# A change to a kernel

A Trainium2 kernel in raw Bass. Each change is traced through the code before it is run; then its result is given, and at the end why.

## The inputs

From the reference program:

~~~python
D_MODEL = 1024
BATCH = 1
SEQ = 1024
DEPTH = 1
N_BRANCH = 4
HEADS = 4
BRANCH_WIDTH = D_MODEL // 4
HEAD_DV = BRANCH_WIDTH // HEADS
RET_DK = HEAD_DV // 2
GLA_DK = HEAD_DV // 2
HGRN_DK = HEAD_DV
RWKV_N = HEAD_DV
RWKV_W_LORA = 64
RWKV_A_LORA = 64
RWKV_G_LORA = 128
GLA_GATE_LORA = 16
GLA_GATE_TEMP = 16.0
CHUNK = 64
RET_ROPE_BASE = 10000.0
RWKV_DECAY_SCALE = 0.6065306597126334
D_FF = 2816
FFN_CONV_WIDTH = 3
PLE_DIM = 256
LN_EPS = 1e-5
HEAD_EPS = 1e-6
RWKV_GN_EPS = 64e-5
ALPHA = (2.0 * DEPTH) ** 0.25
BETA = (8.0 * DEPTH) ** -0.25
RET_COLS = (HEADS * RET_DK, HEADS * RET_DK, BRANCH_WIDTH, BRANCH_WIDTH)
RWKV_COLS = (BRANCH_WIDTH, BRANCH_WIDTH, BRANCH_WIDTH, RWKV_W_LORA, RWKV_A_LORA, RWKV_G_LORA)
GLA_COLS = (HEADS * GLA_DK, HEADS * GLA_DK, BRANCH_WIDTH, GLA_GATE_LORA, BRANCH_WIDTH)
HGRN_COLS = (HEADS * HGRN_DK, HEADS * HGRN_DK, BRANCH_WIDTH, BRANCH_WIDTH)
N_IN = sum(GROUP_COLS)
_first_inputs = first_inputs
HEAD_DIM = 64
BLK = 128
def setup_inputs(seed=0):
    out = dict(first_inputs(seed))
    for name, value in second_inputs(seed + 1).items():
        if name != "x":
            out[name + "_2"] = value
    return out
def setup_inputs(seed=0):
    import zlib
    import numpy as np
    out = dict(_drawn_inputs(seed))
    spreads = {}
    factors = {'norm_mix_g_2': 8.0, 'pool_scale_2': 3.346, 'norm_mlp_g_2': 5.903}
    for name, (base, spread) in spreads.items():
        noise = np.random.default_rng([zlib.crc32(name.encode()), seed]).standard_normal(out[name].shape)
        drawn = base * np.exp(spread * noise) if base else spread * noise
        out[name] = jnp.asarray(drawn.astype(out[name].dtype))
    for name, factor in factors.items():
        out[name] = (out[name] * factor).astype(out[name].dtype)
    return out
~~~

## The kernel

This version passes the check below. Parts that the changes do not touch are left out, as marked.

~~~python
from contextlib import ExitStack
import concourse.bass as bass
import numpy as np
from concourse import mybir
F32 = mybir.dt.float32
F32R = mybir.dt.float32r
I32 = mybir.dt.int32
ACT = mybir.ActivationFunctionType
ALU = mybir.AluOpType
AX = mybir.AxisListType.X
P = 128
T = 1024
D = 1024
KT = D // P
# ... lines 15 to 21 left out
RET0, RWKV0, GLA0, HGRN0, GATE0 = 0, 768, 1792, 2576, 3600
# ... lines 23 to 25 left out
PG = 96
BASE = 16512
KB = 1024
OFF_XH, OFF_XL, OFF_A, OFF_WR, OFF_WH, OFF_WL, OFF_S = (
# ... lines 30 to 32 left out
OFF_TAIL = OFF_LOW + 8 * KB
# ... lines 34 to 62 left out
class Core:
    def __init__(self, nc):
        self.nc = nc
        at = nc.alloc_sbuf_tensor_at
        self.xh = at("x_hi", [P, KT, T], F32R, offset=OFF_XH)
        self.xl = at("x_lo", [P, KT, T], F32R, offset=OFF_XL)
# ... lines 69 to 73 left out
        self.stat, self.square = self.gate[:, 0, :], self.gate[:, 1, :]
        self.ps = nc.alloc_psum_tensor("psum", [P, 8, 512], F32)
    def slot(self, s):
# ... lines 77 to 83 stand in the diff
        self.lo = lo if isinstance(lo, tuple) else (lo, lo)
class Strips:
    def __init__(self, core, sig, runs, fetched=False, ahead=None):
        self.c, self.sig, self.runs, self.fetched, self.ahead = core, sig, runs, fetched, ahead
        self.turns = [sum(r.n for r in runs[:i]) for i in range(len(runs) + 1)]
    def load(self, sp):
        for run, base in zip(self.runs, self.turns):
# ... lines 91 to 102 left out
        if self.ahead:
            done, run = self.turns[-1], self.ahead
# ... lines 105 to 115 left out
    def _turns(self, eng, n, base, turn, peel=False, last=None):
        first = 1 if peel else 0
# ... lines 118 to 125 left out
    def split_hi(self, act, g, s, run, warm=True):
# ... lines 127 to 129 left out
        act.activation(self.c.wh[0:run.rows[s], s, 0:run.nk[s], 0:run.m],
                       self.c.wr[0:run.rows[s], s, 0:run.nk[s], 0:run.m], ACT.Copy).then_inc(self.sig[f"w_hi{s}"], 1)
    def split_lo(self, pool, g, s, run):
        pool.wait_ge(self.sig[f"w_hi{s}"], g + 1)
        pool.tensor_tensor(self.c.wl[0:run.rows[s], s, 0:run.nk[s], 0:run.m],
                           self.c.wr[0:run.rows[s], s, 0:run.nk[s], 0:run.m],
                           self.c.wh[0:run.rows[s], s, 0:run.nk[s], 0:run.m].bitcast(F32), ALU.subtract
                           ).then_inc(self.sig[f"w_lo{s}"], 1)
    def follow(self, eng, split, out, before=None, ahead=True):
        def first():
            if split:
                for s in range(2):
                    split(eng, 0, s, self.runs[0], False)
        if before:
            before(first)
        else:
            first()
        for r, (run, base) in enumerate(zip(self.runs, self.turns)):
            after = self.runs[r + 1] if r + 1 < len(self.runs) else None
            ahead_of = self.ahead if r + 1 == len(self.runs) and ahead else None
            def turn(j, g, warm, run=run, r=r):
                for s in range(2):
                    if split:
                        split(eng, g + 1, s, run, True)
                    if out:
                        out(r, j, g, s)
            def last(j, g, run=run, r=r, after=after, ahead_of=ahead_of):
                for s in range(2):
                    if split and after is not None:
                        split(eng, g + 1, s, after, True)
                    if split and ahead_of is not None and s == 0:
                        split(eng, g + 1, s, ahead_of, True)
                    if out:
                        out(r, j, g, s)
            self._turns(eng, run.n, base, turn, last=last)
    def hi_split(self, act, g, s, run, warm):
        if self.fetched and not warm and s == 0:
            act.sem_inc(self.sig["w_hi0"], 1)
            return
        self.split_hi(act, g, s, run, warm)
# ... lines 170 to 174 left out
    def products(self, pe):
        wh, wl = self.c.wh, self.c.wl
        for run, base in zip(self.runs, self.turns):
            for sem, value in run.ready:
                pe.wait_ge(sem, value)
            def turn(j, g, warm, run=run):
                for s in range(2):
                    pe.wait_ge(self.sig[f"w_lo{s}"], g + 1)
# ... lines 183 to 188 stand in the diff
                        for n, (w, x) in enumerate(((wh, run.hi[s]), (wh, run.lo[s]), (wl, run.hi[s]))):
                            for h in range(2):
                                last = pe.matmul(self.c.ps[0:run.m, 2 * s + h, :], w[0:run.rows[s], s, k, 0:run.m],
# ... lines 192 to 195 left out
def col_strip(w, first, i, rows=D, row0=0, part=P, width=P):
    v = w[row0:row0 + rows, :].rearrange("(k p) n -> p k n", p=part)
    if isinstance(i, int):
        return v[:, :, first + i * width:first + i * width + width]
    return v[:, :, bass.ds(i * width + first, width)]
def flat(ap):
    return ap.rearrange("p a b -> p (a b)")
def at(buf, i):
    if isinstance(i, int):
        return buf[:, i, :]
    return flat(buf[:, bass.ds(i, 1), :])
def colat(buf, i):
# ... lines 208 to 218 stand in the diff
        self.nconst = 48 if self.centre else 32
    def dst(self, k):
        return self.core.a[:, k, :] if self.keep else self.y[:, k % 2, :]
    def lo(self, k):
        return self.sig[f"x_lo{k % 2}"], k // 2 + 1
    def sync(self, sp):
        sig, a = self.sig, self.core.a
# ... lines 226 to 228 left out
        sp.dma_start(self.one[:, :], self.ones).then_inc(sig["norm_consts"], 16)
# ... lines 230 to 232 left out
    def sync_end(self, sp):
        sig = self.sig
        if self.spill is not None:
            sp.dma_start(self.spill.rearrange("(k p) t -> p k t", p=P), self.core.a[:, :, :]).then_inc(sig["spilled"], 16)
            sp.wait_ge(sig["spilled"], 16)
        if self.out is not None:
            for k in range(KT):
                sp.wait_ge(sig["affine"], k + 1)
# ... lines 241 to 243 left out
    def tensor(self, pe):
        sig, ps, a, one = self.sig, self.core.ps, self.core.a, self.one
        pe.wait_ge(sig["norm_consts"], self.nconst)
        if self.centre:
# ... lines 248 to 255 left out
            last.then_inc(sig["mean"], 1)
        if self.summed and not self.centre:
            for h in range(2):
                last = pe.matmul(ps[:, 2 + h, :], one[:, :], self.core.stat[:, 512 * h:512 * h + 512],
# ... lines 260 to 283 stand in the diff
            act.wait_ge(sig["scaled"], k + 1)
            if self.centre:
                act.activation(dst, dst, ACT.Identity, bias=self.bcol[:, k:k + 1], scale=self.wc[:, k:k + 1]
# ... lines 287 to 292 stand in the diff
    def lo_part(self, eng, k):
        eng.wait_ge(self.sig["x_hi"], k + 1)
        eng.tensor_tensor(self.core.xl[:, k, :], self.dst(k), self.core.xh[:, k, :].bitcast(F32), ALU.subtract
                          ).then_inc(self.lo(k)[0], 1)
    def vector(self, dve):
        sig, core, a = self.sig, self.core, self.core.a
        dve.memset(self.epst[:, :], self.eps_value).then_inc(sig["norm_eps"], 1)
        if self.centre:
            dve.wait_ge(sig["mean"], 1)
# ... lines 302 to 306 left out
        for k in range(KT):
            if self.centre:
                dve.wait_ge(sig["centred"], k + 1)
            if not self.keep and k >= 2:
                if self.out is None:
                    dve.wait_ge(*self.lo(k - 2))
                else:
                    dve.wait_ge(sig[f"stored{k - 2}"], 16)
            dve.tensor_tensor(self.dst(k), a[:, k, :], self.rstd[:, :], ALU.mult).then_inc(sig["scaled"], 1)
# ... lines 316 to 322 stand in the diff
class TileSums:
    def __init__(self, core, sig, squares):
        self.core, self.sig, self.squares = core, sig, squares
    def start(self, pool):
        pool.memset(self.core.stat, 0.0).then_inc(self.sig["tile_summed"], 1)
    def scalar(self, act, j, g, s):
        if self.squares:
            act.wait_ge(self.sig[f"out{s}"], g + 1)
            act.wait_ge(self.sig["tile_summed"], j * 2 + (s + 1))
            act.activation(self.core.square, at(self.core.a, j * 2 + s), ACT.Square).then_inc(self.sig["tile_squared"], 1)
    def gpsimd(self, pool, j, g, s):
        if self.squares:
            pool.wait_ge(self.sig["tile_squared"], j * 2 + (s + 1))
            x = self.core.square
        else:
            pool.wait_ge(self.sig[f"out{s}"], g + 1)
            x = at(self.core.a, j * 2 + s)
        pool.wait_ge(self.sig["tile_summed"], j * 2 + (s + 1))
        pool.tensor_tensor(self.core.stat, self.core.stat, x, ALU.add).then_inc(self.sig["tile_summed"], 1)
def norm_phase(nc, core, name, *args, **more):
    with ExitStack() as ctx:
        sig = ctx.enter_context(Signals(nc, name))
        norm = Norm(core, sig, Space(nc, name, (OFF_S, END)), *args, **more)
        block = ctx.enter_context(nc.Block())
        @block.sync
        def _(sp):
            norm.sync(sp)
            norm.sync_end(sp)
        @block.tensor
        def _(pe):
            norm.tensor(pe)
        @block.scalar
        def _(act):
            norm.scalar(act, lambda: None)
        @block.vector
        def _(dve):
            norm.vector(dve)
        @block.gpsimd
        def _(pool):
            norm.gpsimd(pool, lambda: None)
# ... lines 363 to 366 left out
def mix_out_phase(nc, core, name, w, residual=None):
# ... lines 368 to 370 left out
    with ExitStack() as ctx:
        sig = ctx.enter_context(Signals(nc, name))
        st = Strips(core, sig, [Run(KT // 2, lambda j, s: col_strip(w, s * P, j * 2), lambda k: mh[:, k, :],
# ... lines 374 to 380 left out
        def _(act):
            act.activation(mh[:, 0, :], a[:, 0, :], ACT.Copy).then_inc(sig["m_hi"], 1)
            def before(first):
# ... lines 384 to 387 left out
            def residual_in():
              if residual is not None:
                act.wait_ge(sig["m_lo"], KT)
                act.dma_start(a[:, :, :], residual.rearrange("(k p) t -> p k t", p=P)).then_inc(sig["residual"], 16)
# ... lines 392 to 400 left out
        def _(dve):
# ... lines 402 to 405 left out
            if residual is None:
                for k in range(KT):
# ... lines 408 to 411 left out
                    dve.scalar_tensor_tensor(out=a[:, k, :], in0=core.xh[:, k, :].bitcast(F32), scalar=ALPHA,
                                             in1=a[:, k, :], op0=ALU.mult, op1=ALU.add).then_inc(sig["x"], 1)
                dve.wait_ge(sig["x"], KT)
            else:
                dve.wait_ge(sig["residual"], 16)
            def out(r, j, g, s):
                dve.wait_ge(sig[f"mm{s}"], g + 1)
# ... lines 419 to 431 stand in the diff
    if p_in is not None:
        raw, ph, pl = mem("p", [P, 2, T]), mem("p_hi", [P, 2, T], F32R), mem("p_lo", [P, 2, T], F32R)
    with ExitStack() as ctx:
        sig = ctx.enter_context(Signals(nc, name))
        norm = Norm(core, sig, mem, *norm_args, summed=True) if norm_args else None
# ... lines 437 to 444 stand in the diff
        def _(sp):
            if norm:
                norm.sync(sp)
            if p_in is not None:
                sp.dma_start(raw[:, :, :], p_in.rearrange("(k p) t -> p k t", p=P)).then_inc(sig["p"], 16)
            st.load(sp)
# ... lines 451 to 463 stand in the diff
                    if isinstance(g, int) and g == 0:
                        pass
                    else:
                        act.wait_ge(sig["added"], g)
                    act.activation(gate[:, :], core.slot(0), ACT.Sigmoid).then_inc(sig["out0"], 1)
            st.follow(act, st.hi_split, out, before)
# ... lines 470 to 490 stand in the diff
        @block.vector
        def _(dve):
            if norm:
                norm.vector(dve)
            def out(r, j, g, s):
                if s == 0:
                    return
                dve.wait_ge(sig["out0"], g + 1)
                dve.wait_ge(sig["mm1"], g + 1)
                dst = at(core.a, j)
                dve.tensor_tensor(gate[:, :], core.slot(1), gate[:, :], ALU.mult).then_inc(sig["out1"], 1)
                dve.wait_ge(sig["out1"], g + 1)
                if fresh and r == 0:
                    dve.tensor_copy(dst, gate[:, :]).then_inc(sig["added"], 1)
                else:
                    dve.scalar_tensor_tensor(out=dst, in0=dst, scalar=scale, in1=gate[:, :], op0=ALU.mult,
                                             op1=ALU.add).then_inc(sig["added"], 1)
            st.follow(dve, None, out)
def merge_phase(nc, core, name, mem, branches, gates, fetched, ahead):
    raw, gate, prod = mem("raw", [P, 2, T]), core.gate, mem("product", [P, 2, T])
    with ExitStack() as ctx:
        sig = ctx.enter_context(Signals(nc, name))
        runs = [branch_run(*b) for b in branches]
        st = Strips(core, sig, runs, fetched, ahead)
# ... lines 515 to 530 left out
        def _(act):
            def out(r, j, g, s):
                act.wait_ge(sig[f"g_raw{s}"], g * 16 + 16)
                if not (isinstance(g, int) and g == 0):
                    act.wait_ge(sig[f"out{s}"], g)
                act.activation(gate[:, s, :], raw[:, s, :], ACT.Sigmoid).then_inc(sig[f"g{s}"], 1)
                nxt(r, j, g, s)
            def fetch(r, j, s):
                act.dma_start(raw[:, s, :], gate_rows(r, j, s)).then_inc(sig[f"g_raw{s}"], 16)
            def nxt(r, j, g, s):
# ... lines 541 to 544 left out
                    return
                act.wait_ge(sig[f"g{s}"], g + 1)
                fetch(r, j + 1, s)
            for s in range(2):
                fetch(0, 0, s)
            st.follow(act, st.hi_split, out)
        @block.vector
        def _(dve):
            def out(r, j, g, s):
                dve.wait_ge(sig[f"g{s}"], g + 1)
                dve.wait_ge(sig[f"mm{s}"], g + 1)
                dst = at(core.a, j * 2 + s)
                if r == 0:
                    dve.tensor_tensor(dst, core.slot(s), gate[:, s, :], ALU.mult).then_inc(sig[f"out{s}"], 1)
                    return
                dve.tensor_tensor(prod[:, s, :], core.slot(s), gate[:, s, :], ALU.mult).then_inc(sig[f"out{s}"], 1)
                dve.wait_ge(sig[f"out{s}"], g + 1)
                dve.tensor_tensor(dst, dst, prod[:, s, :], ALU.add).then_inc(sig["added"], 1)
            st.follow(dve, None, out)
def branch_run(w, yh, yl, rows=P):
    nk = w.shape[0] // rows
    return Run(KT // 2, lambda j, s: col_strip(w, s * P, j * 2, rows=w.shape[0], part=rows), yh, yl, nk=(nk, nk), rows=rows)
def mlp_phase(nc, core, name, w_in, w_out, norm_args):
# ... lines 568 to 570 left out
    xh, xl = x_parts(core)
    chunks = FF2 // (KT * P)
    with ExitStack() as ctx:
        sig = ctx.enter_context(Signals(nc, name))
        norm = Norm(core, sig, Space(nc, name + "_norm", (OFF_S + 32 * KB, END)), *norm_args, keep=False, summed=True)
        runs = []
# ... lines 577 to 580 left out
        st = Strips(core, sig, runs)
# ... lines 582 to 596 left out
            def out(r, j, g, s):
                if r == len(runs) - 1:
                    sums.scalar(act, j, g, s)
                if r % 2:
                    return
                f = hidden(r, j, s)
                act.wait_ge(sig[f"mm{s}"], g + 1)
                act.activation(relu[:, s, :], core.slot(s), ACT.Relu).then_inc(sig[f"out{s}"], 1)
                act.wait_ge(sig["squared"], f + 1)
                act.activation(at(hh, j * 2 + s), h[:, s, :], ACT.Copy).then_inc(sig["h_hi"], 1)
# ... lines 607 to 610 left out
            def out(r, j, g, s):
                if r % 2:
                    dve.wait_ge(sig[f"mm{s}"], g + 1)
                    dst = at(core.a, j * 2 + s)
                    dve.tensor_tensor(dst, dst, core.slot(s), ALU.add).then_inc(sig[f"out{s}"], 1)
                    return
                f = hidden(r, j, s)
                dve.wait_ge(sig[f"out{s}"], g + 1)
                dve.wait_ge(sig["h_lo"], f)
                dve.tensor_tensor(h[:, s, :], relu[:, s, :], relu[:, s, :], ALU.mult).then_inc(sig["squared"], 1)
# ... lines 621 to 625 left out
            def out(r, j, g, s):
                if r == len(runs) - 1:
                    sums.gpsimd(pool, j, g, s)
                if r % 2:
                    return
                f = hidden(r, j, s)
                pool.wait_ge(sig["h_hi"], f + 1)
                pool.tensor_tensor(at(hl, j * 2 + s), h[:, s, :], at(hh, j * 2 + s).bitcast(F32), ALU.subtract
                                   ).then_inc(sig["h_lo"], 1)
# ... lines 635 to 642 left out
    xh, xl = x_parts(core)
    chunks = [(0, 8), (8, 8), (16, 6)]
    with ExitStack() as ctx:
        sig = ctx.enter_context(Signals(nc, name))
        runs = []
# ... lines 648 to 652 left out
        st = Strips(core, sig, runs, fetched=True)
# ... lines 654 to 667 left out
            def out(r, j, g, s):
                if r % 2:
                    return
                f = tile_no(r, j)
                if s == 0:
                    act.wait_ge(sig["mm0"], g + 1)
                    act.activation(u[:, 0, :], core.slot(0), ACT.Copy, scale=colat(taps[:, 2, :], f)
                                   ).then_inc(sig["tap2"], 1)
                else:
                    act.wait_ge(sig["out0"], g + 1)
                    act.activation(u[:, 1, :], u[:, 0, :], ACT.Gelu_apprx_tanh).then_inc(sig["gelu"], 1)
                    act.wait_ge(sig["out1"], g + 1)
                    act.activation(at(hh, j), gate[:, 0, :], ACT.Copy).then_inc(sig["h_hi"], 1)
# ... lines 681 to 683 left out
            def out(r, j, g, s):
                if r % 2:
                    dve.wait_ge(sig[f"mm{s}"], g + 1)
                    dst = at(core.a, j * 2 + s)
                    dve.tensor_tensor(dst, dst, core.slot(s), ALU.add).then_inc(sig[f"out{s}"], 1)
                    return
                f = tile_no(r, j)
                if s == 0:
                    dve.wait_ge(sig["tap2"], f + 1)
                    dve.scalar_tensor_tensor(out=u[:, 0, 1:T], in0=core.slot(0)[:, 0:T - 1],
                                             scalar=colat(taps[:, 1, :], f), in1=u[:, 0, 1:T],
                                             op0=ALU.mult, op1=ALU.add).then_inc(sig["tap1"], 1)
                    dve.wait_ge(sig["tap1"], f + 1)
                    dve.scalar_tensor_tensor(out=u[:, 0, 2:T], in0=core.slot(0)[:, 0:T - 2],
                                             scalar=colat(taps[:, 0, :], f), in1=u[:, 0, 2:T],
                                             op0=ALU.mult, op1=ALU.add).then_inc(sig["out0"], 1)
                else:
                    dve.wait_ge(sig["mm1"], g + 1)
                    dve.wait_ge(sig["gelu"], f + 1)
                    dve.wait_ge(sig["h_lo"], f)
                    dve.tensor_tensor(gate[:, 0, :], core.slot(1), u[:, 1, :], ALU.mult).then_inc(sig["out1"], 1)
# ... lines 705 to 708 left out
            def out(r, j, g, s):
                if r == len(runs) - 1:
                    sums.gpsimd(pool, j, g, s)
                if r % 2 or s == 0:
                    return
                f = tile_no(r, j)
                pool.wait_ge(sig["h_hi"], f + 1)
                pool.tensor_tensor(at(hl, j), gate[:, 0, :], at(hh, j).bitcast(F32), ALU.subtract
                                   ).then_inc(sig["h_lo"], 1)
            st.follow(pool, st.lo_split, out)
def project_phase(nc, core, name, runs, outs, w_tok=None, zv=None, tokens=None, consts=None, last_vector=None, norm=None,
                  fetched=False, ahead=None, beside=None):
    ps = core.ps
    with ExitStack() as ctx:
        sig = ctx.enter_context(Signals(nc, name))
# ... lines 724 to 729 left out
        st = Strips(core, sig, feat + ([Run(1, lambda j, s: w_tok(s), None, None)] if w_tok else []), fetched, ahead)
        pe_st = Strips(core, sig, feat)
        block = ctx.enter_context(nc.Block())
        tokens = tokens or (lambda buf, k, j: buf[:, k, j * P:j * P + P])
# ... lines 734 to 748 left out
            def out(r, j, g, s):
                if r >= len(feat):
                    return
                if side:
                    side.scalar_out(act, r, s)
                act.wait_ge(sig[f"mm{s}"], g + 1)
                outs[r](act, j, s, core.slot(s)).then_inc(sig[f"taken{s}" if last_vector else f"out{s}"], 1)
# ... lines 756 to 783 left out
                def out(r, j, g, s):
                    dve.wait_ge(sig[f"taken{s}"], g + 1)
                    last_vector(dve, r, j, s, core.slot(s)).then_inc(sig[f"out{s}"], 1)
# ... lines 787 to 806 left out
class Shade:
    def __init__(self, core, sig, w, gates, t0, count, ahead):
        self.c, self.sig, self.w, self.gates, self.t0, self.count = core, sig, w, gates, t0, count
        self.ahead, self.chunk = ahead, 0
# ... lines 811 to 813 left out
        sig, s = self.sig, i % 2
# ... lines 815 to 839 left out
    def split_hi(self, act, i):
        s, run = i % 2, self.ahead
        if i > self.count:
            return
        r, nk, m = (P, KT, P) if i < self.count else (run.rows[0], run.nk[0], run.m)
# ... lines 845 to 847 left out
    def split_lo(self, pool, i):
        s, run = i % 2, self.ahead
        if i > self.count:
            return
        r, nk, m = (P, KT, P) if i < self.count else (run.rows[0], run.nk[0], run.m)
# ... lines 853 to 875 left out
class AttentionShade:
    def __init__(self, core, sig, w, col0, gates, count):
        self.c, self.sig, self.w, self.col0, self.gates, self.count = core, sig, w, col0, gates, count
    def fetch(self, act, i):
        act.dma_start(self.c.wr[:, i % 2], col_strip(self.w, self.col0, i)).then_inc(self.sig[f"w_raw{i % 2}"], 16)
    def split_hi(self, act, i):
        if i < self.count:
            act.wait_ge(self.sig[f"w_raw{i % 2}"], 16 * (i // 2 + 1))
            act.activation(self.c.wh[:, i % 2], self.c.wr[:, i % 2], ACT.Copy).then_inc(self.sig[f"w_hi{i % 2}"], 1)
# ... lines 885 to 894 left out
    def take(self, act, q):
        i, h = q // 2, q % 2
        act.wait_ge(self.sig["g_mm"], q + 1)
# ... lines 898 to 908 left out
    def end(self, act):
# ... lines 910 to 912 left out
    def split_all_lo(self, pool):
        for i in range(self.count):
            pool.wait_ge(self.sig[f"w_hi{i % 2}"], i // 2 + 1)
            pool.tensor_tensor(self.c.wl[:, i % 2], self.c.wr[:, i % 2], self.c.wh[:, i % 2].bitcast(F32),
                               ALU.subtract).then_inc(self.sig[f"w_lo{i % 2}"], 1)
    def half(self, pe, q):
        s, h = q // 2 % 2, q % 2
        if h == 0:
            pe.wait_ge(self.sig[f"w_lo{s}"], q // 4 + 1)
        if q:
            pe.wait_ge(self.sig["g_taken"], q)
        for k in range(KT):
            for j, (w, x) in enumerate(((self.c.wh, self.c.xh), (self.c.wh, self.c.xl), (self.c.wl, self.c.xh))):
                last = pe.matmul(self.c.ps[:, 7, :], w[:, s, k, :], x[:, k, 512 * h:512 * h + 512],
                                 start=(k == 0 and j == 0), stop=(k == 7 and j == 2))
        last.then_inc(self.sig["g_mm"], 1)
class Ring:
    def __init__(self, core, sig, steps, pairs, shade=None, table=None):
        self.c, self.sig, self.steps, self.pairs, self.shade, self.table = core, sig, steps, pairs, shade, table or {}
        self.place = {step: i for i, step in enumerate(steps)}
    def bank(self, name, unit):
        i = self.place[name, unit] % self.pairs
        return self.c.ps[:, 2 * i:2 * i + 2, :].rearrange("p a b -> p (a b)")
# ... lines 936 to 942 left out
    def full(self, eng, name, unit):
        eng.wait_ge(self.sig["pe"], self.place[name, unit] + 1)
        return self.bank(name, unit)
LEVELS = (64, 32, 16, 8, 4, 2, 1)
def linear_mixer(nc, core, name, kind, mem, z, zv, yh, yl, y0, k, ahead, shaded):
# ... lines 948 to 968 left out
    first = ["qs", "ks"] if ret else ["qk", "gate"] if gla else []
# ... lines 970 to 981 left out
    with ExitStack() as ctx:
        sig = ctx.enter_context(Signals(nc, name))
        per_unit = 1 if ret else 2
        shade = Shade(core, sig, *shaded, per_unit * len(units), ahead)
        table = {}
# ... lines 987 to 997 left out
        t0_, t1_, sq = (nc.alloc_sbuf_tensor_at(f"{name}_tail{i}", [P, H], F32, offset=OFF_TAIL + 2 * KB * i)
                        for i in range(3))
        t0, t1, sq = t0_[:, :], t1_[:, :], sq[:, :]
# ... lines 1001 to 1188 left out
        def _(dve):
# ... lines 1190 to 1214 left out
            for n, (u, hf) in enumerate(units):
# ... lines 1216 to 1244 left out
                else:
# ... lines 1246 to 1268 left out
                    def take(i):
# ... lines 1270 to 1275 left out
                        if i < 7:
                            L = LEVELS[i]
# ... lines 1278 to 1332 left out
        def _(pool):
# ... lines 1334 to 1343 left out
            for n, (u, hf) in enumerate(units):
# ... lines 1345 to 1368 left out
                else:
                    for i in range(7):
# ... lines 1371 to 1373 left out
                        L = LEVELS[i]
# ... lines 1375 to 1391 left out
def rwkv_mixer(nc, core, mem, z, yh, yl, y0, k, ahead, shaded):
# ... lines 1393 to 1421 left out
    y, sq = halves(l16)
# ... lines 1423 to 1435 left out
    def j4v(x):
        return x.rearrange("p (j t) -> p j t", t=P)
# ... lines 1438 to 1445 stand in the diff
                if 0 <= n - back < len(units):
                    order.append((x, n - back))
            if n < len(units):
                order += [(x, n) for x in steps[2:-2]]
# ... lines 1450 to 1454 left out
        def need(eng, n, *names):
            for x in names:
                eng.wait_ge(sig[x], n + 1)
        @block.sync
        def _(sp):
            for dst, src in ((cst[:, :, :], k["rwkv_masks"]), (ident[:, :], k["ident"]), (heads[:, :], k["heads"]),
                             (hmean[:, :], k["head_mean"]), (ones[:, :], k["ones"]), (wa2[0:64, :], k["w2"]),
                             (wa2[64:128, :], k["a2"]), (g2[:, :], k["g2"]), (pc[:, :, 0:7], k["params"])):
                sp.dma_start(dst, src).then_inc(sig["consts"], 16)
            shade.load(sp)
        @block.tensor
        def _(pe):
            pe.wait_ge(sig["consts"], NCONST)
            pe.wait_ge(sig["squashed"], 2)
            def mean(n):
# ... lines 1470 to 1476 left out
            for n, (u, hf) in enumerate(units):
# ... lines 1478 to 1483 left out
                def each(b, lhs, rhs):
# ... lines 1485 to 1524 left out
                before = "out_X8"
# ... lines 1526 to 1796 left out
def attention_phase(nc, core, mem, qks, vs, scratch, k, shaded):
    ob, bias = mem("out", [P, 2, NC, 4, 66]), mem("bias", [P, 2, 2, P])
    sb, pt = mem("scores", [P, 2, 4, 2 * P]), mem("probs_t", [P, 2, 8, P])
    ident, neg = mem("ident", [P, P]), mem("neg_max", [P, 2, 4])
    ps = core.ps
    units = [(g, h, hf) for g in range(3) for h in range(4) for hf in range(2)]
    N = len(units)
    def before(g, j):
# ... lines 1805 to 1810 left out
    def tokens(g, buf, tile, row, first, n=1):
# ... lines 1812 to 1818 left out
    with ExitStack() as ctx:
        sig = ctx.enter_context(Signals(nc, "att"))
        shade = AttentionShade(core, sig, *shaded)
        early = [n + n // 3 for n in range(N)]
# ... lines 1823 to 1830 left out
        def _(sp):
            sp.dma_start(ident[:, :], k["ident"]).then_inc(sig["ident"], 16)
            for h in range(14):
# ... lines 1834 to 1837 left out
                if h % 4 == 1 and h > 1:
# ... lines 1839 to 1841 left out
                    src = ob[:, g % 2].rearrange("p j h e -> p j (h e)")
                    dst = scratch[:, g, :]
                    if g == 0:
                        sp.dma_start(dst.rearrange("(j p) c -> p j c", p=P), src).then_inc(sig["stored0"], 16)
                    elif g == 1:
                        v = dst.rearrange("(b p z) c -> z b p c", b=2, z=4)
                        for j in range(NC):
                            sp.dma_start(v[j // 2, j % 2], src[:, j]).then_inc(sig["stored1"], 16)
                    else:
                        sp.dma_start(dst.rearrange("(p j) c -> p j c", j=NC), src).then_inc(sig["stored2"], 16)
# ... lines 1852 to 1855 left out
        def _(pe):
            def scores(n):
# ... lines 1858 to 1862 left out
                for i in range(4):
# ... lines 1864 to 1867 left out
                    else:
                        last = pe.matmul(b[:, i, P:2 * P], q, tokens(g, qks[g], 2 + tile, row, j), start=True, stop=True)
                last.then_inc(sig["s"], 1)
            pe.wait_ge(sig["ident"], 16)
            scores(0)
            for n, (g, h, hf) in enumerate(units):
                if n + 1 < N:
                    scores(n + 1)
                shade.half(pe, early[n])
                pe.wait_ge(sig["exp"], n + 1)
                if n:
                    pe.wait_ge(sig["t_out"], n)
                for i, b in blocks(g, hf):
                    last = pe.transpose(t_bank[:, 2 * i + b, :], sb[:, n % 2, i, b * P:b * P + P], ident[:, :])
                last.then_inc(sig["t"], 1)
                if late[n] is not None:
                    shade.half(pe, late[n])
                pe.wait_ge(sig["t_out"], n + 1)
                if n:
                    pe.wait_ge(sig["o_out"], n)
# ... lines 1888 to 1910 left out
        def _(dve):
            for n, (g, h, hf) in enumerate(units):
# ... lines 1913 to 1936 left out
                c0 = P if g == 2 else 0
# ... lines 1938 to 1947 left out
        def _(act):
# ... lines 1949 to 1953 left out
            for n, (g, h, hf) in enumerate(units):
                act.wait_ge(sig["neg"], n + 1)
                c0 = P if g == 2 else 0
# ... lines 1957 to 1978 left out
class MergeAndPool:
    def __init__(self, core, sig, mem, scratch, ah, al, pz, k):
        self.core, self.sig, self.scratch, self.ah, self.al, self.pz, self.k = core, sig, scratch, ah, al, pz, k
# ... lines 1982 to 1991 left out
        sig, w, r, acc, tmp = self.sig, self.w, self.r, self.acc, self.tmp
# ... lines 1993 to 2020 left out
    def vector_tile(self, dve, tile):
        win, pz, link = POOL_WIN[tile // 2], self.pz, self.link
        src, d, b = pz[:, tile, :], 1, 0
        while d < win:
# ... lines 2025 to 2027 left out
            src, d, b = dst, 2 * d, 1 - b
# ... lines 2029 to 2050 left out
def pool_phase(nc, core, mem, pz, ph, pl, a, ahead):
    wg, sc = mem("w_grp", [PG, 8, 2 * PG]), mem("scale", [PG, 8])
    with ExitStack() as ctx:
        sig = ctx.enter_context(Signals(nc, "pool"))
# ... lines 2055 to 2080 left out
        def _(pe):
            pe.wait_ge(sig["consts"], 32)
            for o in range(8):
                g, half = o // 2, o % 2
                if o >= 2:
                    pe.wait_ge(sig["lo"], o - 1)
# ... lines 2087 to 2091 left out
def second_block(nc, core, a, k, out, gates):
    xh, xl = x_parts(core)
# ... lines 2094 to 2096 left out
    def order(g):
        def tokens(buf, kt, j):
            x = buf[:, kt, :]
            if g == 0:
                return x[:, j * P:j * P + P]
            if g == 1:
                return x.rearrange("p (l z) -> p z l", z=4)[:, j // 2, (j % 2) * P:(j % 2) * P + P]
            return x.rearrange("p (l z) -> p z l", z=8)[:, j, :]
        return tokens
    residual = nc.dram_tensor("residual", (D, T), F32, kind="Internal").ap()
    norm = (Space(nc, "rms_mix", (OFF_S + 32 * KB, OFF_S + 64 * KB)), k["mean"], a["norm_mix_g_2"], None, 1e-6)
    qk_runs = [Run(2, lambda j, s, g=g: col_strip(w, g * 256 + s * P, j * (ATT_W // P)), xh, xl) for g in range(3)]
    pool_runs = [Run(1, lambda j, s, g=g: col_strip(w, 3 * ATT_W + s * PG, 2 * g, width=PG), xh, xl, m=PG)
                 for g in reversed(range(4))]
    for g in range(3):
# ... lines 2112 to 2118 stand in the diff
    attention_phase(nc, core, Space(nc, "att", (OFF_A, OFF_A + 32 * KB), (OFF_T + 8 * KB, END)), qks, vs, scratch, k,
                    (w, gate0, gates, 2 * KT))
# ... lines 2121 to 2123 left out
    ph = nc.alloc_sbuf_tensor_at("pool_hi", [PG, 8, T], F32R, offset=OFF_S + 16 * KB)
# ... lines 2125 to 2187 left out
    def out(act, j, s, psum):
        return act.activation(at(z, j * 2 + (z0 + s)), psum, func)
    return out
def program(nc, a, out):
    core = Core(nc)
    k = {n[2:]: v for n, v in a.items() if n.startswith("k_")}
    xh, xl = x_parts(core)
# ... lines 2195 to 2213 left out
        dst = at(z, j * 2 + s)[:, 1:T]
# ... lines 2215 to 2223 left out
    project_phase(nc, core, "hgrn_in",
                  [hgrn_run,
                   Run(1, lambda j, s: col_strip(w, HGRN0 + 768, s), xh, xl)],
                  [into(z, 0), into(z, 4, ACT.Silu)], w_tok=lambda s: col_strip(w, HGRN0 + 512, s), zv=zv, fetched=True)
    linear_mixer(nc, core, "hgrn", "hgrn", Space(nc, "hgrn", (OFF_T, END), *y_free(0, 2), *y_free(4, 6)),
                 z, zv, yh, yl, 6, k, gla_run, (w, gates, 12))
    z = nc.alloc_sbuf_tensor_at("gla_z", [P, 6, T], F32, offset=OFF_A)
    zv = nc.alloc_sbuf_tensor_at("gla_v", [P, NC, 256], F32, offset=OFF_A + 24 * KB)
    project_phase(nc, core, "gla_in",
                  [gla_run,
                   Run(1, lambda j, s: col_strip(w, GLA0 + 512, 0), xh, xl),
                   Run(1, lambda j, s: col_strip(w, GLA0 + 528, s), xh, xl)],
                  [into(z, 0), lambda act, j, s, psum: act.activation(z[:, 2 + 3 * s, :], psum, ACT.Copy),
                   into(z, 3, ACT.Silu)],
                  w_tok=lambda s: col_strip(w, GLA0 + 256, s), zv=zv, fetched=True)
    linear_mixer(nc, core, "gla", "gla", Space(nc, "gla", (OFF_T, END), *y_free(0, 2)), z, zv, yh, yl, 4,
                 dict(k, gla_w2=a["gla_w2"], gla_b=a["gla_b"]), ret_run, (w, gates, 20))
# ... lines 2241 to 2252 left out
    mix_out_phase(nc, core, "mix_out", a["w_mix_out"])
    gated_phase(nc, core, "ple", Space(nc, "ple", (OFF_S, END)),
# ... lines 2255 to 2261 stand in the diff
def layout(i):
    c = np.ascontiguousarray
# ... lines 2264 to 2297 left out
~~~

## The check

Each version is built for the chip and then run in the instruction-level simulator with its race detector on. The run must end, and the outputs must be finite and agree with the reference within bounds. A version can fail by a data race, a semaphore race, a deadlock, NaN or inf, wrong values, a read of memory that it has not written, or a refusal by the build. The simulator fills memory that was never written with NaN and refuses most reads of bytes that still belong to an earlier tile.

## Change 1, to the kernel above

~~~diff
--- before.py
+++ after.py
@@ -77,7 +77,8 @@
         return self.ps[:, 2 * s:2 * s + 2, :].rearrange("p a b -> p (a b)")
 class Run:
     def __init__(self, n, src, hi, lo, nk=(KT, KT), rows=P, m=P, ready=(),
-                 each=None):
+                 each=None, second=None):
+        self.second = second
         self.n, self.src, self.nk, self.m, self.ready, self.each = n, src, nk, m, ready, each
         self.rows = rows if isinstance(rows, tuple) else (rows, rows)
         self.hi = hi if isinstance(hi, tuple) else (hi, hi)
@@ -183,6 +184,8 @@
                     if not (isinstance(g, int) and g == 0):
                         pe.wait_ge(self.sig[f"out{s}"], g)
                     nk = run.nk[s]
+                    if run.second is not None and isinstance(j, int) and j == 0 and s == 1:
+                        pe.wait_ge(*run.second)
                     for k in range(nk):
                         if run.each is not None and isinstance(j, int) and j == 0 and s == 0:
                             pe.wait_ge(*run.each(k))
@@ -208,11 +211,11 @@
     return buf[:, i:i + 1] if isinstance(i, int) else buf[:, bass.ds(i, 1)]
 class Norm:
     def __init__(self, core, sig, mem, ones, w, b, eps, x_in=None, keep=True, out=None, spill=None, split=True,
-                 summed=False):
-        self.summed = summed
+                 summed=False, sum_squares=False):
+        self.summed, self.sum_squares = summed, sum_squares
         self.core, self.sig, self.ones, self.w, self.b, self.eps_value = core, sig, ones, w, b, eps
         self.x_in, self.keep, self.out, self.spill, self.split = x_in, keep, out, spill, split and out is None
-        self.centre = b is not None
+        self.centre, self.pooled = b is not None, 5
         self.one, self.wc, self.bcol = mem("ones", [P, P]), mem("w", [P, KT]), mem("b", [P, KT])
         self.sq, self.sd, self.epst = mem("sq", [P, 2, T]), mem("sd", [P, T]), mem("eps", [P, 1])
         self.rstd, self.y = mem("rstd", [P, T]), None if keep else mem("y", [P, 2, T])
@@ -260,24 +263,37 @@
                                  start=True, stop=True)
             last.then_inc(sig["sq_summed"], KT)
             return
-        for k in range(KT):
-            pe.wait_ge(sig["sq"], k + 1)
+        if not self.centre:
+            for k in range(KT):
+                pe.wait_ge(sig["sq"], k + 1)
+                for h in range(2):
+                    last = pe.matmul(ps[:, 2 + h, :], one[:, :], self.sq[:, k % 2, 512 * h:512 * h + 512],
+                                     start=(k == 0), stop=(k == KT - 1))
+                last.then_inc(sig["sq_summed"], 1)
+            return
+        for k in range(self.pooled, KT + 1):
+            if k < KT:
+                pe.wait_ge(sig["sq"], k + 1)
+                x = self.sq[:, k % 2, :]
+            else:
+                pe.wait_ge(sig["sq_pooled"], self.pooled)
+                x = self.core.stat
             for h in range(2):
-                last = pe.matmul(ps[:, 2 + h, :], one[:, :], self.sq[:, k % 2, 512 * h:512 * h + 512],
-                                 start=(k == 0), stop=(k == KT - 1))
-            last.then_inc(sig["sq_summed"], 1)
+                last = pe.matmul(ps[:, 2 + h, :], one[:, :], x[:, 512 * h:512 * h + 512],
+                                 start=(k == self.pooled), stop=(k == KT))
+        last.then_inc(sig["sq_summed"], KT)
     def scalar(self, act, first):
         sig, core = self.sig, self.core
         for k in range(0 if self.summed and not self.centre else KT):
             if self.centre:
                 act.wait_ge(sig["centred"], k + 1)
             if k >= 2:
-                act.wait_ge(sig["sq_summed"], k - 1)
+                act.wait_ge(sig["sq_pooled" if self.centre else "sq_summed"], k - 1)
             act.activation(self.sq[:, k % 2, :], core.a[:, k, :], ACT.Square).then_inc(sig["sq"], 1)
-        first()
         act.wait_ge(sig["norm_eps"], 1)
         act.wait_ge(sig["sq_summed"], KT)
         act.activation(self.sd[:, :], core.slot(1), ACT.Sqrt, bias=self.epst[:, 0:1]).then_inc(sig["sd"], 1)
+        first()
         act.wait_ge(sig["norm_consts"], self.nconst)
         for k in range(KT):
             dst = self.dst(k)
@@ -287,6 +303,11 @@
                                ).then_inc(sig["affine"], 1)
             else:
                 act.activation(dst, dst, ACT.Copy, scale=self.wc[:, k:k + 1]).then_inc(sig["affine"], 1)
+            if self.sum_squares:
+                act.wait_ge(sig["affine"], k + 1)
+                if k >= 2:
+                    act.wait_ge(sig["tile_summed"], k)
+                act.activation(self.sq[:, k % 2, :], dst, ACT.Square).then_inc(sig["tile_squared"], 1)
             if self.split:
                 act.wait_ge(sig["affine"], k + 1)
                 act.activation(core.xh[:, k, :], dst, ACT.Copy).then_inc(sig["x_hi"], 1)
@@ -316,7 +337,24 @@
             if self.split and k % 2 == 1:
                 self.lo_part(dve, k - 1)
     def gpsimd(self, pool, first):
+        sig, stat = self.sig, self.core.stat
+        if self.centre:
+            pool.wait_ge(sig["mean"], 1)
+            for k in range(self.pooled):
+                pool.wait_ge(sig["sq"], k + 1)
+                if k:
+                    pool.wait_ge(sig["sq_pooled"], k)
+                    pool.tensor_tensor(stat, stat, self.sq[:, k % 2, :], ALU.add).then_inc(sig["sq_pooled"], 1)
+                else:
+                    pool.tensor_copy(stat, self.sq[:, 0, :]).then_inc(sig["sq_pooled"], 1)
         first()
+        if self.sum_squares:
+            pool.wait_ge(sig["sq_summed"], KT)
+            pool.memset(stat, 0.0).then_inc(sig["tile_summed"], 1)
+            for k in range(KT):
+                pool.wait_ge(sig["tile_squared"], k + 1)
+                pool.wait_ge(sig["tile_summed"], k + 1)
+                pool.tensor_tensor(stat, stat, self.sq[:, k % 2, :], ALU.add).then_inc(sig["tile_summed"], 1)
         if self.split:
             for k in range(1, KT, 2):
                 self.lo_part(pool, k)
@@ -419,13 +457,13 @@
                 dst = at(a, j * 2 + s)
                 dve.tensor_tensor(dst, dst, core.slot(s), ALU.add).then_inc(sig[f"out{s}"], 1)
             st.follow(dve, None, out)
-def gated_run(branch, ready=(), each=None, x=(None, None), y=(None, None)):
+def gated_run(branch, each=None, second=None, x=(None, None), y=(None, None)):
     gw, g0, w, rows, pt = branch[:5]
     def src(j, s):
         if s == 0:
             return col_strip(gw, g0, j)
         return col_strip(w, 0, j, rows=rows, part=pt)
-    return Run(KT, src, (x[0], y[0]), (x[1], y[1]), nk=(KT, rows // pt), rows=(P, pt), ready=ready, each=each)
+    return Run(KT, src, (x[0], y[0]), (x[1], y[1]), nk=(KT, rows // pt), rows=(P, pt), each=each, second=second)
 def gated_phase(nc, core, name, mem, branches, fresh, p_in=None, norm_args=None, fetched=False, ahead=None, scale=1.0):
     gate = mem("gate", [P, T])
     xh, xl = x_parts(core)
@@ -437,8 +475,8 @@
         runs = []
         for b in branches:
             y = b[5:] if p_in is None else ((lambda k: ph[:, k, :]), (lambda k: pl[:, k, :]))
-            runs.append(gated_run(b, [(sig["p_lo"], 1)] if p_in is not None and not norm else (),
-                                  norm.lo if norm else None, (xh, xl), y))
+            runs.append(gated_run(b, norm.lo if norm else None, (sig["p_lo"], 1) if p_in is not None else None,
+                                  (xh, xl), y))
         st = Strips(core, sig, runs, fetched, ahead)
         block = ctx.enter_context(nc.Block())
         @block.sync
@@ -451,13 +489,15 @@
         @block.scalar
         def _(act):
             def before(first):
-                if p_in is not None:
-                    act.wait_ge(sig["p"], 16)
-                    act.activation(ph[:, :, :], raw[:, :, :], ACT.Copy).then_inc(sig["p_hi"], 1)
+                def both():
+                    first()
+                    if p_in is not None:
+                        act.wait_ge(sig["p"], 16)
+                        act.activation(ph[:, :, :], raw[:, :, :], ACT.Copy).then_inc(sig["p_hi"], 1)
                 if norm:
-                    norm.scalar(act, first)
+                    norm.scalar(act, both)
                 else:
-                    first()
+                    both()
             def out(r, j, g, s):
                 if s == 0:
                     act.wait_ge(sig["mm0"], g + 1)
@@ -470,21 +510,19 @@
         @block.gpsimd
         def _(pool):
             def before(first):
+                if norm:
+                    norm.gpsimd(pool, first)
+                else:
+                    first()
                 if p_in is not None:
                     pool.wait_ge(sig["p_hi"], 1)
                     pool.tensor_tensor(pl[:, :, :], raw[:, :, :], ph[:, :, :].bitcast(F32), ALU.subtract
                                        ).then_inc(sig["p_lo"], 1)
-                if norm:
-                    norm.gpsimd(pool, first)
-                else:
-                    first()
             st.follow(pool, st.lo_split, None, before)
         @block.tensor
         def _(pe):
             if norm:
                 norm.tensor(pe)
-            if p_in is not None:
-                pe.wait_ge(sig["p_lo"], 1)
             if norm:
                 pe.wait_ge(sig["rstd"], 1)
             st.products(pe)
@@ -1438,8 +1476,8 @@
     with ExitStack() as ctx:
         sig = ctx.enter_context(Signals(nc, name))
         shade = Shade(core, sig, *shaded, 3 * len(units), ahead)
-        table = {"wa": 1, "norm": 1, "tr1": 6, "tr2": 1, "J2": 2, "X2": 1, "J4": 1, "J8t": 1, "X8": 1, "T16": 1,
-                 "T32": 1, "T64": 1, "TA": 1, "c0": 2, "c1": 1, "c2": 1, "c3": 1}
+        table = {"tr1": 8, "tr2": 1, "J2": 1, "X2": 1, "J4": 1, "X4": 1, "X8": 1, "T16": 1, "W16": 1,
+                 "T32": 1, "T64": 1, "TA": 1, "PP": 1, "c0": 1, "c1": 1, "c2": 1, "c3": 1}
         order = []
         for n in range(len(units) + 1):
             for x, back in (("wa", 0), ("mean", 1), ("norm", 0), ("var", 1)):
@@ -2112,7 +2150,7 @@
         project_phase(nc, core, f"qkv{g}",
                       [qk_runs[g]],
                       [into(qks[g], 0)], w_tok=lambda s, g=g: col_strip(w, 2 * ATT_W + g * 256, s), zv=vs[g],
-                      tokens=order(g), norm=(norm, dict(keep=False, spill=residual)) if g == 0 else None,
+                      tokens=order(g), norm=(norm, dict(keep=False, spill=residual, summed=True)) if g == 0 else None,
                       fetched=g > 0, ahead=qk_runs[g + 1] if g < 2 else None)
     gate0 = 3 * ATT_W + 768
     scratch = nc.dram_tensor("attention", (T, 3, 4 * 66), F32, kind="Internal").ap()
@@ -2255,7 +2293,7 @@
                 [(a["w_ple_gate"], 0, a["w_ple_proj"], 256, P)], False, p_in=a["p"],
                 norm_args=(k["mean"], a["ln_mix_w"], a["ln_mix_b"], 1e-5), scale=ALPHA, ahead=ffn_run(a["w_ffn_up"], 0, 8))
     ffn_phase(nc, core, "ffn", a["w_ffn_up"], a["ffn_conv"], a["w_ffn_down"])
-    norm_phase(nc, core, "ln_ffn", k["mean"], a["ln_ffn_w"], a["ln_ffn_b"], 1e-5, split=False, summed=True)
+    norm_phase(nc, core, "ln_ffn", k["mean"], a["ln_ffn_w"], a["ln_ffn_b"], 1e-5, split=False, summed=True, sum_squares=True)
     second_block(nc, core, a, k, out, gates)
 def tiles_of(v, m=P):
     return np.ascontiguousarray(v.reshape(-1, m).T)
~~~

### Trace

1. The hunks, in the diff's order:
   - `Run` gains `second`, a (semaphore, value) pair.
   - `Strips.products` adds a PE wait on `run.second` at `j == 0`, `s == 1`.
   - `Norm.__init__` gains `sum_squares` and sets `self.pooled` to 5.
   - `Norm.tensor` is split. The uncentred loop stays as it was. The centred loop runs k from `pooled` to KT, its last trip takes `core.stat` in place of a `sq` slot, and it raises `sq_summed` once by KT. It writes `ps` banks 2 and 3.
   - `Norm.scalar`: the slot-reuse wait becomes `sq_pooled` when centred, and `first()` moves behind the Sqrt. With `sum_squares`, a second Square pass fills `sq` and raises `tile_squared`.
   - `Norm.gpsimd` accumulates squares into `stat` and raises `sq_pooled`. With `sum_squares` it then accumulates again and raises `tile_summed`.
   - `gated_run` and `gated_phase`: the `p_lo` wait moves from before the products into `second`, and the `p` splits move behind `first()` on ACT and behind `norm.gpsimd` on Pool.
   - The `rwkv` shade `table` is rewritten.
   - `qkv0` uses `summed=True`, and `ln_ffn` uses `sum_squares=True`.

2. `second`: for `ple`, PE waits for `p_lo >= 1` before the first s = 1 product. Pool raises `p_lo` once, after `norm.gpsimd` returns. Could the s = 0 products stand in the way of Pool? They wait for `x_lo` through `run.each(k)`, and Pool's share of those comes from `lo_part(pool, k)`, which precedes the `p` split. The order has no cycle. The first read of `pl` and `ph` is in the s = 1 products, behind `p_hi` and then `p_lo`. This closes on `pe.wait_ge(*run.second)`.

3. Moving `first()` behind the Sqrt: can Pool's `first()`, which waits for `w_hi0`, block the sums? Pool's five accumulations stand before its `first()`, and PE's statistics precede `st.products(pe)`. ACT reaches `first()` only after `sq_summed >= KT`, so weight splitting waits for the statistics but the statistics do not wait for weights. No cycle comes from this move itself.

4. Reuse of `stat`: with centre set, the mean is formed first on PE, and for a summed norm `stat` is where the previous phase left its sums. Pool overwrites `stat` with `pool.tensor_copy(stat, self.sq[:, 0, :])`. Is the mean matmul done by then? Pool first runs `pool.wait_ge(sig["mean"], 1)`, which is attached to the last matmul by `last.then_inc(sig["mean"], 1)`. The Trainium skill says that matmuls start and complete in program order and that engine-attached updates fire on completion, so this closes.

5. The centred square chain, counted by hand. ACT writes slot `k % 2` and raises `sq` to k + 1, with this wait first for k >= 2: `act.wait_ge(sig["sq_pooled" if self.centre else "sq_summed"], k - 1)`.
   - Pool runs `for k in range(self.pooled)`, that is k = 0 to 4. The copy at k = 0 brings `sq_pooled` to 1, and the adds at k = 1, 2, 3, 4 bring it to 2, 3, 4, 5. Then the loop ends.
   - ACT k = 0 and 1: no slot wait.
   - ACT k = 2: needs 1, met when Pool has taken slot 0.
   - ACT k = 4: needs 3, met after Pool's k = 2.
   - ACT k = 5: needs 4, met after Pool's k = 3; slot 1 is free.
   - ACT k = 6: needs 5, met after Pool's k = 4; slot 0 is free.
   - ACT k = 7: needs 6. Pool has made its last increment, at 5.

6. Can anything else bring `sq_pooled` to 6? PE's centred loop takes k = 5 and k = 6 from `sq`, but its trips raise nothing inside the loop; `last.then_inc(sig["sq_summed"], KT)` stands after it and raises another semaphore. Pool's later `sum_squares` block raises `tile_summed`. DVE's printed lines raise `norm_eps` and `scaled`. `lo_part` raises `x_lo`. DVE lines 302 to 306 are left out, but the diff does not alter them, and the printed producers of `sq_pooled` are exactly the two in `gpsimd`. The counting there, with `pool.wait_ge(sig["sq_pooled"], k)` before the k-th add, also assumes a start at zero and no other producer.

7. The blocked state follows. ACT stands at k = 7 with `sq` at 7. PE has used k = 5 (`sq >= 6`) and k = 6 (`sq >= 7`), and stands at k = 7 on `sq >= 8`. `sq_summed` stays at 0, so ACT would not pass its `sq_summed >= KT` wait either. Pool in `ple` goes on into `first()` and waits for `w_hi0`, which ACT raises only after the Sqrt. In `ln_ffn` Pool would wait for `sq_summed`. Nobody left can make the sixth increment. The loop length is KT whenever centre is set: `range(0 if self.summed and not self.centre else KT)`, so `summed` does not skip it.

8. Where it is met: the `ple` norm has `a["ln_mix_b"]`, so `b is not None` and centre is true. It is the first printed centred norm, and `ln_ffn` would meet the same count later.

9. The `sum_squares` pass, briefly: the memset brings `tile_summed` to 1 and the add for k brings it to k + 2. ACT at k >= 2 waits for k, which means the add of k - 2 is done and the slot is free. The memset follows `sq_summed >= KT`, so PE has finished with `stat`. The counts agree, and `qkv0` would find its sums in `stat`.

10. The `rwkv` table: the old values add up to 24, and the new ones to 8 plus sixteen ones, 24 again. Whether each new key (`X4`, `W16`, `PP`) is a step name lies in left-out lines, so nothing is concluded from it.

11. Weighing: the only certain fault is the count in step 5, where ACT asks for 6 and Pool supplies 5. It does not depend on timing, and it holds on every schedule. Possible trouble in the `rwkv` table is unseen. The forecast is a hang at the eighth square of the `ple` norm, with ACT, PE and Pool all waiting.

Verdict before the run: it deadlocks (chance of passing: 3 in 100).

### Result

The version deadlocked.

~~~text
DeadlockException: Deadlock detected!
simulate(): machine quiescent with 29 timeline(s) still parked — deadlock:
  core 0 I-133: parked on SemWait { wait: SyncWait { sync_type: semaphore, id: 117, ant_name: Some("rwkv_in_sq_pooled"), wait_mode: sem_ge_imm, wait_value: Some(6), wait_reg: None }, receive_overhead_ns: 8 }
  core 0 I-243: parked on SemWait { wait: SyncWait { sync_type: semaphore, id: 121, ant_name: Some("rwkv_in_w_hi0"), wait_mode: sem_ge_imm, wait_value: Some(1), wait_reg: None }, receive_overhead_ns: 35 }
  core 0 I-282: parked on SemWait { wait: SyncWait { sync_type: semaphore, id: 120, ant_name: Some("rwkv_in_sd"), wait_mode: sem_ge_imm, wait_value: Some(1), wait_reg: None }, receive_overhead_ns: 7 }
[cut]
~~~

## Trying a fix

Step 5 found it: I-133, waiting for `rwkv_in_sq_pooled` to reach 6, is ACT's k = 7. It shows already in `rwkv_in`, before step 8's `ple`; the cut message's `w_hi0` and `sd` waits follow. Pool must supply a sixth square, so `pooled` becomes 6 for every centred norm.

~~~diff
--- before.py
+++ after.py
@@ -216,5 +216,5 @@
         self.core, self.sig, self.ones, self.w, self.b, self.eps_value = core, sig, ones, w, b, eps
         self.x_in, self.keep, self.out, self.spill, self.split = x_in, keep, out, spill, split and out is None
-        self.centre, self.pooled = b is not None, 5
+        self.centre, self.pooled = b is not None, 6
         self.one, self.wc, self.bcol = mem("ones", [P, P]), mem("w", [P, KT]), mem("b", [P, KT])
         self.sq, self.sd, self.epst = mem("sq", [P, 2, T]), mem("sd", [P, T]), mem("eps", [P, 1])
~~~

Pool now takes k = 0 to 5, so `sq_pooled` ends at 6, ACT's largest demand. Slot 1 is free for k = 7 because its last reader, k = 5, is Pool's. PE takes squares 6 and 7, whose slots are not rewritten before `sq_summed` reaches KT, then `stat` behind `sq_pooled >= 6`. No space changes. The risk is a second fault hidden behind the hang, in the `rwkv` table or the left-out lines. Chance of passing: 88 in 100.

The patched version passed the check.

The pass confirms the count and that no other fault showed in this check; it was not run on a chip. The patch cures the fault and keeps the pooling; only PE's direct reading of tile 5 is given up. "Pool must supply a sixth square" is too strong: PE could instead have signalled its release of tile 5. Placing the `w_hi0` and `sd` waits after it rests partly on left-out lines. The `rwkv` table was not tested alone.

## Why change 1 failed

The deciding rule is arithmetic in the code: no wait may exceed the increments that can reach it. Before the change, PE read every `sq` slot and raised `sq_summed` once per tile, and ACT waited for that same semaphore, so each slot's reader signalled its release. A chip would hang too, because the Trainium skill names unsatisfiable semaphore waits as a cause of hangs; not run.

The trace in hindsight. Step 5 decided it, and the patched version's pass bears it out. Step 8, "Where it is met: the `ple` norm", is false: the parked semaphore is `rwkv_in_sq_pooled`, so an earlier centred norm in left-out lines met it. Step 11 repeats this with "the eighth square of the `ple` norm", and step 7 with "Pool in `ple`": `ple` was never reached. In step 2, "The first read of `pl` and `ph` is in the s = 1 products" is false for `ph`: Pool's subtraction reads it first, after `p_hi`. Step 10 rightly concluded nothing about keys that lie in left-out lines; its two sums of 24 recount correctly. The message settles step 6's doubt about another producer. No second fault showed.

To carry over. When a ring of buffers is split between two consumers, list for each reuse of a slot which consumer last read it, and check that the semaphore waited on is raised by that consumer, or by an instruction ordered after its read, and often enough for the last trip.
